# A change to a kernel

A Trainium2 kernel in Tile. Each change is traced through the code before it is run; then its result is given, and at the end why.

## The inputs

From the reference program:

~~~python
D_MODEL = 2048
BATCH = 1
SEQ = 512
DEPTH = 1
N_META = 16
MIX_WIDTH = D_MODEL
SSM_WIDTH = MIX_WIDTH // 2
ATTN_WIDTH = MIX_WIDTH - SSM_WIDTH
SSM_GROUP_CH = 16
SSM_GROUPS = SSM_WIDTH // SSM_GROUP_CH
SSM_STATE = 64
ATTN_HEAD_DIM = 64
ATTN_HEADS = ATTN_WIDTH // ATTN_HEAD_DIM
Q_BLOCK = 128
D_FF = (11 * D_MODEL) // 4
CONV_W = 3
IN_PROJ = SSM_WIDTH + 3 * ATTN_WIDTH
RMS_EPS = 1e-6
DT_MIN = 1e-3
DT_MAX = 1e-1
kernel_name = "hymba_s5_stickbreak_convffn"
_first_inputs = setup_inputs
_narrow_inputs = setup_inputs
~~~

The reference program's inputs, by name, type and shape:

~~~text
x: float32 [1, 512, 2048]
meta_tokens: float32 [16, 2048]
norm_mix_g: float32 [1, 2048]
w_in: float32 [1, 2048, 4096]
ssm_lambda_re: float32 [1, 64, 64]
ssm_lambda_im: float32 [1, 64, 64]
ssm_log_dt: float32 [1, 64]
ssm_b_re: float32 [1, 64, 64, 16]
ssm_b_im: float32 [1, 64, 64, 16]
ssm_c_re: float32 [1, 64, 16, 64]
ssm_c_im: float32 [1, 64, 16, 64]
ssm_d: float32 [1, 64, 16]
w_glu: float32 [1, 1024, 1024]
b_glu: float32 [1, 1024]
g_ssm_out: float32 [1, 1024]
g_attn_out: float32 [1, 1024]
w_out: float32 [1, 2048, 2048]
norm_ffn_g: float32 [1, 2048]
w_up: float32 [1, 2048, 11264]
conv_w: float32 [1, 3, 11264]
conv_b: float32 [1, 11264]
w_down: float32 [1, 5632, 2048]
norm_final_g: float32 [2048]
~~~

## The kernel

This version passes the check below. Parts that the changes do not touch are left out, as marked.

~~~python
import math
from contextlib import ExitStack
import numpy as np
import concourse.bass as bass
import concourse.tile as tile
from concourse import mybir
from concourse._compat import with_exitstack
F32 = mybir.dt.float32
F32R = mybir.dt.float32r
BF16 = mybir.dt.bfloat16
I32 = mybir.dt.int32
U32 = mybir.dt.uint32
AF = mybir.ActivationFunctionType
ALU = mybir.AluOpType
PSUM = bass.MemoryType.PSUM
DRAM = bass.MemoryType.DRAM
P = 128
D = 2048
NM = 16
SEQ = 512
L = NM + SEQ
T0 = 14
LT = L - T0
KT = D // P
DFF = 5632
NF = DFF // P
EPS = 1e-6
NC4 = L // 4
NEG = -1.0e30
PERIOD = 1600.0
PERATT = 900.0
SLACK = 3
PERX = 1100.0
HOLD = True
MIR = 60
LAGS = (2, 4, 6)
V_GMIX, V_GSSM, V_GATT, V_GFFN, V_GFIN, V_BGLU, V_CB = 0, 16, 24, 32, 48, 64, 72
V_CW = V_CB + 2 * NF
V_N = V_CW + 6 * NF
ORD = [o for p in range(8) for o in (p, p + 8)]
PROD = ("11", "s1", "s2", "s4", "s3", "12", "22")
NEEDS = {"11": ("11",), "s1": ("s1",), "s2": (), "s4": ("12",), "s3": ("s3",), "12": ("12",), "22": ("22",)}
BLOCKS = {"11": ("11",), "12": ("12",), "22": ("22",), "s1": ("21", "22"), "s3": ("21", "11")}
SUMS = {"s2": ("s1", "11"), "s4": ("s2", "12")}
READS = {x: [n for n in SUMS if x in SUMS[n]] + ["split"] for x in PROD}
ND = 6
def build(tc, io, nslots=67, manual=True):
    nc = tc.nc
    ctx = ExitStack()
    with ctx:
        if manual:
            ctx.enter_context(tc.manual_schedule())
        cst = ctx.enter_context(tc.tile_pool(name="cst", bufs=1))
        wp = ctx.enter_context(tc.tile_pool(name="wp", bufs=3))
        sl = ctx.enter_context(tc.tile_pool(name="sl", bufs=nslots))
        psd = ctx.enter_context(tc.tile_pool(name="psd", bufs=3, space=PSUM))
        psz = ctx.enter_context(tc.tile_pool(name="psz", bufs=4, space=PSUM))
        psy = ctx.enter_context(tc.tile_pool(name="psy", bufs=1, space=PSUM))
        dram = ctx.enter_context(tc.tile_pool(name="dram", bufs=1, space=DRAM))
        phase = [None, None]
        def open_phase(name):
            if phase[0] is not None:
                phase[1].__exit__(None, None, None)
            phase[0] = None
            if name:
                phase[1] = tc.tile_pool(name=name, bufs=2)
                phase[0] = phase[1].__enter__()
        def small(shape, tag, dt=F32, bufs=1):
            uid[0] += 1
            return phase[0].tile(list(shape), dt, tag=tag, bufs=bufs, name=f"{tag}_{uid[0]}")
        V, S, G, PE = nc.vector, nc.scalar, nc.gpsimd, nc.tensor
        uid = [0]
        def slot(shape, dt=F32):
            uid[0] += 1
            return sl.tile(list(shape), dt, tag="s", name=f"s{uid[0]}")
        table = [None]
        def act(out, in_, func, **kw):
            if func in (AF.Exp, AF.Ln):
                if table[0] != "explog":
                    S.preload_act_table_set("natural_log_exp_and_others")
                table[0] = "explog"
            elif func not in (AF.Abs, AF.Square, AF.Copy, AF.Identity):
                table[0] = func
            S.activation(out, in_, func, **kw)
        def tt(e, out, a, b, op):
            e.tensor_tensor(out, a, b, op=op)
        def mul(e, out, a, b):
            e.tensor_tensor(out, a, b, op=ALU.mult)
        def add(e, out, a, b):
            e.tensor_tensor(out, a, b, op=ALU.add)
        def sub(e, out, a, b):
            e.tensor_tensor(out, a, b, op=ALU.subtract)
        vec = cst.tile([P, V_N], F32, name="vec")
        def vcol(off, j):
            return vec[:, off + j : off + j + 1]
        consts = cst.tile([P, 2, P], F32, name="consts")
        ident = consts[:, 0, :]
        ones = consts[:, 1, :]
        identb = cst.tile([P, P], BF16, name="identb")
        mask0 = cst.tile([P, P], BF16, name="mask0")
        mask = cst.tile([P, P], BF16, name="mask")
        mask5 = cst.tile([64, 16], F32, name="mask5")
        steady = cst.tile([P, L], F32, name="steady")
        epsc = cst.tile([P, 1], F32, name="epsc")
        def make_consts():
            G.memset(steady, 1.0)
            S.copy(identb, ident)
            for m, base in ((mask0, 12), (mask, 0)):
                t = slot([P, P])
                G.memset(t, 0.0)
                f = slot([P, P])
                G.affine_select(f, t, pattern=[[-1, P]], compare_op=ALU.is_ge, fill=NEG, base=base, channel_multiplier=1)
                S.copy(m, f)
            nc.sync.dma_start(mask5, io["mask5"])
        win_t = lambda c: [io["w_in"][c - 3][:, 8 * i : 8 * i + 8, :] for i in range(2)]
        plan, resident = [], set()
        plan += [io["w_in0"][i] for i in range(6)]
        for j in range(3, 8):
            plan += win_t(j)
        for un in range(4):
            for base in (16, 24, 8):
                for p in range(2):
                    plan += win_t(base + 2 * un + p)
        plan += [io["w_glu"][j] for j in range(8)]
        plan += [io["w_out"][o][:, 0:8, :] for o in range(KT)]
        plan += [io["w_out"][o][:, 8:16, :] for o in ORD]
        plan += [(f, n) for f in range(NF) for n in PROD]
        plan += [io["w_down"][c, o] for c in range(ND) for o in range(KT)]
        for o in range(8):
            plan.append(io["w_down4"][0, o])
            resident.add(len(plan))
            plan.append(io["w_down4"][1, o])
        wraw, wsp, done = {}, {}, set()
        pos = [0]
        group, ssum = {}, {}
        def fetch(i):
            if not i < len(plan) or i in done or i in wraw:
                return
            if isinstance(plan[i], tuple):
                f, n = plan[i]
                g = group.setdefault(f, {})
                for blk in NEEDS[n]:
                    if blk in g:
                        continue
                    if blk[0] == "1":
                        g[blk] = wp.tile([P, 8, P], F32, tag="raw", name=f"wu{f}_{blk}")
                    elif blk == "s1":
                        g[blk] = phase[0].tile([P, 8, P], F32, tag="S", bufs=3, name=f"wu{f}_{blk}")
                    else:
                        g[blk] = phase[0].tile([P, 8, P], F32, tag="raw2", bufs=2, name=f"wu{f}_{blk}")
                    for r, k in enumerate(BLOCKS[blk]):
                        x = 8 * (int(k[1]) - 1)
                        src = io["w_up"][f if k[0] == "1" else NF + f][:, x : x + 8, :]
                        if r == 0:
                            nc.sync.dma_start(g[blk], src)
                        else:
                            nc.gpsimd.dma_start(g[blk], src, accum_op=ALU.add)
                return
            n = plan[i].shape[1]
            raw = wp.tile([P, 8, P], F32, tag="raw", name=f"wr{i}")
            for r in [slice(0, 3), slice(3, 8)] if i == 0 else [slice(0, n)]:
                nc.sync.dma_start(raw[:, r], plan[i][:, r])
            wraw[i] = raw
        def prep(i):
            if not i < len(plan) or i in done or i in ssum:
                return
            fetch(i)
            if not isinstance(plan[i], tuple):
                return
            f, n = plan[i]
            g = group[f]
            def total(a, b):
                uid[0] += 1
                t = phase[0].tile([P, 8, P], F32, tag="S", bufs=3, name=f"S{uid[0]}")
                add(V, t, a, b)
                return t
# ... lines 177 to 181 left out
        def used(f, x, by):
            left = group[f].setdefault("left", {k: set(v) for k, v in READS.items()})
            left[x].discard(by)
            if not left[x]:
                del group[f][x], left[x]
            if not left:
                del group[f]
        whi_of = {}
        def split_hi(i):
            if not i < len(plan) or i in done or i in whi_of:
                return
            prep(i)
            raw = ssum[i] if i in ssum else wraw[i]
            n = 8 if i in ssum else plan[i].shape[1]
            hi = wp.tile([P, 8, P], F32R, tag="whi", name=f"wh{i}")
            for r in [slice(0, 3), slice(3, 8)] if i == 0 else [slice(0, n)]:
                S.copy(hi[:, r], raw[:, r])
            whi_of[i] = hi
        def split_lo(i):
            if not i < len(plan) or i in done:
                return
            split_hi(i)
            done.add(i)
            n = 8
            if i in ssum:
                raw = ssum.pop(i)
                used(*plan[i], "split")
            else:
                raw = wraw.pop(i)
                n = plan[i].shape[1]
            hi = whi_of.pop(i)
            lo = wp.tile([P, 8, P], F32R, tag="wlo", name=f"wl{i}")
            for r in [slice(0, 3), slice(3, 8)] if i == 0 else [slice(0, n)]:
                sub(V, lo[:, r], raw[:, r], hi[:, r].bitcast(F32))
            wsp[i] = (hi, lo)
        def split_w(i):
            if i < len(plan) and i not in done and i not in wsp:
                if i in resident:
                    fetch(i)
                    raw = wraw.pop(i)
                    done.add(i)
                    parts = ([], [])
                    for x in range(2):
                        hi, lo = slot([P, 4, P], F32R), slot([P, 4, P], F32R)
                        S.copy(hi, raw[:, 4 * x : 4 * x + 4, :])
                        sub(V, lo, raw[:, 4 * x : 4 * x + 4, :], hi.bitcast(F32))
                        for y in range(4):
                            parts[0].append(hi[:, y, :])
                            parts[1].append(lo[:, y, :])
                    wsp[i] = parts
                    return
                split_lo(i)
        def next_w():
            i = pos[0]
            pos[0] += 1
            split_w(i)
            split_w(i + 1)
            return wsp.pop(i)
        def ahead():
            split_w(pos[0] + 1)
            fetch(pos[0] + 2)
            fetch(pos[0] + 3)
        lanes = []
        credit = [0.0]
        period = [PERIOD]
        hold = [False]
        def step():
            for g in list(lanes[0]):
                if next(g, "end") == "end":
                    lanes[0].remove(g)
            if not lanes[0]:
                lanes.pop(0)
        def pulse(ns):
            if hold[0]:
                return
            credit[0] += ns
            while credit[0] >= period[0]:
                credit[0] -= period[0]
                if lanes:
                    step()
        def drain():
            while lanes:
                step()
        def mm3(ps, whi, wlo, xhi, xlo, start, stop, **kw):
            PE.matmul(ps, whi, xhi, start=start, stop=False, **kw)
            PE.matmul(ps, whi, xlo, start=False, stop=False, **kw)
            PE.matmul(ps, wlo, xhi, start=False, stop=stop, **kw)
        def bank(shape, pool=psd, tag="d"):
            uid[0] += 1
            return pool.tile(list(shape), F32, tag=tag, name=f"{tag}{uid[0]}")
        turn = [0]
        def dbank(shape):
            turn[0] += 1
            if len(lanes) != 2 or (turn[0] > 2 and turn[0] % 4 != 2):
                return bank(shape)
            return bank(shape, psz, "z") if turn[0] == 2 else bank(shape, psy, "y")
        def dense(kts, halves, evac, mid=None, cut=lambda x, a, b: x[:, a:b]):
            n = len(kts)
            widths = [int(np.prod(cut(kts[0][0], a, b).shape[1:])) for a, b in halves]
            pss = [dbank([P, x]) for x in widths]
            for k in range(0, n, 8):
                w = next_w()
                for i, (a, b) in enumerate(halves):
                    for j in range(8):
                        xh, xl = kts[k + j]
# ... lines 287 to 295 left out
        def rms(*args, **kw):
            for _ in rms_steps(*args, **kw):
                pass
        def rms_steps(out, acc, parts, width, pool=(psy, "y"), last=()):
            n = range(len(parts))
            lo = parts[0][0]
            v, y, t = [[x[:, a - lo : b - lo] for a, b in parts] for x in [slot([P, 528]) for _ in range(3)]]
            for i, (a, b) in enumerate(parts):
                ps = bank([P, b - a], *(pool if i == 0 or pool[0] is psd else (psz, "z")))
                PE.matmul(ps, ones, acc[:, a:b], start=True, stop=not last)
                for x in last:
                    PE.matmul(ps, ones, x, start=False, stop=x is last[-1])
                act(t[i], ps, AF.Ln, bias=epsc, scale=1.0 / width)
                V.tensor_scalar(v[i], ps, 1.0 / width, EPS, op0=ALU.mult, op1=ALU.add)
                ps = None
            yield
            for i in n:
                act(y[i], t[i], AF.Exp, scale=-0.5)
            yield
            for i in n:
# ... lines 316 to 321 left out
        def rstd_tile():
            uid[0] += 1
            return cst.tile([P, 528], F32, tag="rstd", bufs=2, name=f"rstd{uid[0]}")
        def acc_square(acc, first, x, n):
            if first:
                act(acc[:, :n], x, AF.Square)
            else:
                q = slot([P, 528])
                act(q[:, :n], x, AF.Square)
                add(G, acc[:, :n], acc[:, :n], q[:, :n])
        def split_high(x, g, n):
            hi, lo = slot([P, n], F32R), slot([P, n], F32R)
            S.mul(hi, x, g)
            return (hi, lo), (lo, x, g, hi)
        def split_low(lo, x, g, hi):
            V.scalar_tensor_tensor(lo, x, g, hi.bitcast(F32), op0=ALU.mult, op1=ALU.subtract)
        def split(x, g=None, n=528):
            hi = slot([P, n], F32R)
            lo = slot([P, n], F32R)
            if g is None:
                S.copy(hi, x)
                sub(V, lo, x, hi.bitcast(F32))
            else:
                S.mul(hi, x, g)
                V.scalar_tensor_tensor(lo, x, g, hi.bitcast(F32), op0=ALU.mult, op1=ALU.subtract)
            return hi, lo
        def ssm_params(sp):
# ... lines 349 to 359 left out
            def new():
                return small([P, 32], "p", bufs=24)
            def ts(a, s1, o1, s2=None, o2=None):
                r = new()
                if o2 is None:
                    e.tensor_scalar(r, a, s1, None, op0=o1)
                else:
                    e.tensor_scalar(r, a, s1, s2, op0=o1, op1=o2)
                return r
            def t2(a, b, op):
                r = new()
                e.tensor_tensor(r, a, b, op=op)
                return r
            def stt(a, s, b, o1, o2):
                r = new()
                e.scalar_tensor_tensor(r, a, s, b, op0=o1, op1=o2)
                return r
            MAGIC = 12582912.0
            def rint(a, scale):
                r = ts(a, scale, ALU.mult, MAGIC, ALU.add)
                return ts(r, MAGIC, ALU.subtract)
# ... lines 381 to 394 left out
            M, A, SU = ALU.mult, ALU.add, ALU.subtract
# ... lines 396 to 441 left out
            AK = small([P, 2, 5, 32], "AK")
# ... lines 443 to 463 left out
            def cmul_small(o, a, b):
                t1 = small([P, 2, 32], "c1", bufs=2)
                t2_ = small([P, 2, 32], "c2", bufs=2)
                mul(e, t1, a[:, 0:1, :].to_broadcast([P, 2, 32]), b)
                mul(e, t2_, a[:, 1:2, :].to_broadcast([P, 2, 32]), b)
                sub(e, o[:, 0, :], t1[:, 0, :], t2_[:, 1, :])
                add(e, o[:, 1, :], t1[:, 1, :], t2_[:, 0, :])
# ... lines 471 to 475 left out
            def newc():
                return small([P, 2, 32], "cw", bufs=11)
            def csq(a):
                o = newc()
                cmul_small(o, a, a)
                return o
# ... lines 482 to 533 left out
            AR = small([P, 2, 4, 32], "AR")
# ... lines 535 to 543 left out
            PB = [slot([P, 4, P]) for _ in range(2)]
            HB = [slot([P, 4, P]) for _ in range(4)]
            BB = [slot([P, 4, P]) for _ in range(2)]
            TB = slot([P, 4, P])
# ... lines 548 to 551 left out
        udram = dram.tile([8, 4, 32, 4, NC4], F32, name="udram")
        ydram = dram.tile([8, 4, 32, 4, NC4], F32, name="ydram")
        uready = [0]
        SP, BT = {}, {}
        def ssm_lane():
            open_phase("ssm")
            yield from ssm_params(SP)
            yield from ssm_prep(0, SP)
            for _ in range(SLACK):
                yield
            for j in range(8):
                while uready[0] <= j:
                    yield
                yield from ssm_main(j, SP, ssm_prep(j + 1, SP) if j < 7 else iter(()))
            open_phase(None)
        halves = [slice(0, 64), slice(64, 128)]
        loaded = {}
        def chunks_in(j):
            if j not in loaded:
                loaded[j] = slot([P, 4, NC4])
                nc.sync.dma_start(loaded[j], udram[j].rearrange("s x q c -> (s x) q c"))
            return loaded[j]
        def ssm_prep(j, sp):
            q0 = 4 * j
            qs = slice(q0, q0 + 4)
            P0, P1 = sp["P0"], sp["P1"]
            BT[j] = bt = {}
            E = [slot([P, 4, NC4]) for _ in range(2)]
            def outer(t, ax):
                return t[:, :, qs].rearrange("p n q -> p q n").unsqueeze(ax).to_broadcast([P, 4, 6, 12])
            def v4(t):
                return t.rearrange("p q (a b) -> p q a b", b=12)
            def rotation(c):
                ta, tb = slot([P, 4, 72]), slot([P, 4, 72])
                mul(V, v4(ta), outer(P1[0], 3), outer(P0[c], 2))
                mul(V, v4(tb), outer(P1[1], 3), outer(P0[1 - c], 2))
                tt(V, E[c][:, :, MIR:], ta, tb, ALU.subtract if c == 0 else ALU.add)
            def mirror(c):
                act(E[c][:, :, MIR - 1 :: -1], E[c][:, :, MIR + 1 : 2 * MIR + 1], AF.Copy, scale=1.0 - 2.0 * c)
            full = [P, 4, 4, 16]
            def blk(t):
                return [
                    t[64 * x : 64 * x + 64].rearrange("p q (s i h) -> p s q i h", s=4, i=2)[:, :, :, x, :] for x in range(2)
                ]
            def cplx(c, a, b):
                t = [small([P, 256], "x", bufs=8).rearrange("p (s q h) -> p s q h", q=4, h=16) for i in range(2)]
                mul(V, t[0], a[0], b[c])
                mul(V, t[1], a[1], b[1 - c])
                tt(V, t[0], t[0], t[1], ALU.subtract if c == 0 else ALU.add)
                return t[0]
            def place(t, out):
                for hf, r in enumerate(halves):
                    S.copy(blk(out)[hf], t[r])
            def place_b(c):
                for x, r in enumerate(halves):
                    b = sp["bbar"][c][r, qs, :]
                    act(blk(BB[c])[x], b.unsqueeze(1).to_broadcast([64, 4, 4, 16]), AF.Copy, scale=1.0 - 2.0 * c)
            PB, HB, BB = sp["PB"], sp["HB"][j % 2], sp["BB"]
            rep = lambda t: t[:, qs, :].unsqueeze(1).to_broadcast(full)
# ... lines 611 to 617 left out
            Dk = slot([P, 4, NC4])
            S.copy(Dk[:, :, 1:], sp["mag4"][:, qs].unsqueeze(2).to_broadcast([P, 4, NC4 - 1]))
            G.memset(Dk[:, :, 0:1], 0.0)
            yield
# ... lines 622 to 636 left out
        def ssm_main(j, sp, ahead):
            q0 = 4 * j
            bt = BT.pop(j)
            E, Dk, HB = bt["E"], bt["Dk"], bt["HB"]
            PB, BB, TB = sp["PB"], sp["BB"], sp["TB"]
            U = chunks_in(j)
            GT = []
            for c in range(2):
                ps = bank([P, 4, P], psz, "z")
                for q in range(4):
                    PE.transpose(ps[:, q, :], PB[c][:, q, :], ident)
                g = slot([P, 4, P])
                S.copy(g, ps)
                GT.append(g)
            ps = bank([P, 4, P], psz, "z")
            for q in range(4):
                for c in range(2):
                    PE.matmul(
                        ps[:, q, :], BB[c][:, q, :], HB[c][:, q, :],
                        start=q == 0 and c == 0, stop=q == 3 and c == 1, skip_group_check=True,
                    )
            next(ahead, None)
            yield
            Vc = [slot([P, 4, NC4]) for _ in range(2)]
            for c in range(2):
                for x in range(2):
                    pv = bank([P, 2, NC4], psz, "z")
                    for q in range(2):
                        PE.matmul(
                            pv[:, q, :], GT[c][:, 2 * x + q, :], U[:, 2 * x + q, :],
                            start=q == 0, stop=q == 1, skip_group_check=True,
                        )
                    act(Vc[c][:, 2 * x : 2 * x + 2, :], pv, AF.Copy, scale=1.0 - 2.0 * c)
                if c == 0:
                    for s in range(4):
                        r = slice(32 * s, 32 * s + 32)
                        S.copy(TB[r, :, 32 * s :], ps[r, :, 0 : P - 32 * s])
            next(ahead, None)
            yield
# ... lines 676 to 687 left out
            yield
            sub(V, Vc[0], t[0], t[1])
            add(V, Vc[1], t[2], t[3])
            yield
            W = [slot([P, 4, NC4]) for _ in range(2)]
# ... lines 693 to 713 left out
            add(V, St[0][:, :, 1:], t[0][:, :, :n1], t[1][:, :, :n1])
            sub(V, St[1][:, :, 1:], t[2][:, :, :n1], t[3][:, :, :n1])
            yield
            next(ahead, None)
            yield
            next(ahead, None)
            yield
            del loaded[j]
            if uready[0] > j + 1:
                chunks_in(j + 1)
            for _ in ahead:
                pass
            Y = slot([P, 4, NC4])
            for x in range(2):
                ps = bank([P, 2, NC4], psz, "z")
                for q in range(2):
                    qq = 2 * x + q
                    PE.matmul(ps[:, q, :], TB[:, qq, :], U[:, qq, :], start=q == 0, stop=False, skip_group_check=True)
                    PE.matmul(ps[:, q, :], HB[0][:, qq, :], St[0][:, qq, :], start=False, stop=False, skip_group_check=True)
                    PE.matmul(ps[:, q, :], HB[1][:, qq, :], St[1][:, qq, :], start=False, stop=q == 1, skip_group_check=True)
                act(Y[:, 2 * x : 2 * x + 2, :], ps, AF.Gelu_apprx_tanh)
            nc.sync.dma_start(ydram[j].rearrange("t x q c -> (t x) q c"), Y)
            yield
        qkv = dram.tile([3, 8, P, L], F32, name="qkv")
        QT, KTS, VT = 0, 1, 2
        qkv_ready = [0]
        yatt = [None] * 8
        ydone = dram.tile([8, P, LT], F32, name="ydone")
        def at_tile(n, m):
            return small([P, 528], "at", bufs=6)[:n, :m]
        class Unit:
            def __init__(self, u):
                self.u = u
                self.ks, self.qs, self.vts = [], [], []
                self.st, self.yps = {}, {}
            def load(self, what):
                return_ = []
                for p in range(2):
                    t = slot([P, L])
                    a = 12 if what == QT else 0
                    nc.sync.dma_start(t[:, a:], qkv[what, 2 * self.u + p, :, a:])
                    return_.append(t)
                return return_
            def loads(self):
                self.kf, self.qf, self.vf = self.load(KTS), self.load(QT), self.load(VT)
            def prep(self):
                kf, qf, vf = self.kf, self.qf, self.vf
                self.vf = None
                for t in kf:
                    self.ks.append(split(t))
                yield
                for p in range(2):
                    dct = {}
                    hi, lo = slot([P, 500], F32R), slot([P, 500], F32R)
                    S.copy(hi, qf[p][:, 13:513])
                    sub(V, lo, qf[p][:, 13:513], hi.bitcast(F32))
                    dct["Q"] = (hi, lo)
                    hl = [small([P, 4, 16], "qt", F32R, bufs=8) for x in range(2)]
                    for x in hl:
                        G.memset(x.bitcast(U32), 0)
                    for i in range(2):
                        r = slice(64 * i, 64 * i + 64)
                        S.copy(hl[0][r, 2 * p + i, :], qf[p][r, 512:528])
                        sub(V, hl[1][r, 2 * p + i, :], qf[p][r, 512:528], hl[0][r, 2 * p + i, :].bitcast(F32))
                    dct["T"] = hl
                    self.qs.append(dct)
                    yield
                for v in vf:
                    vt = slot([P, 4, P])
                    vt4 = small([16, P], "vt4", bufs=4)
                    ps = bank([P, 4, P], psz, "z")
                    for t in range(4):
                        PE.transpose(ps[:, t, :], v[:, P * t : P * t + P], ident)
                    S.copy(vt, ps)
                    ps = bank([16, P], psz, "z")
                    PE.transpose(ps, v[:, 512:528], ident)
                    S.copy(vt4, ps)
                    self.vts.append((vt, vt4))
                    yield
                for p in range(2):
                    yatt[2 * self.u + p] = slot([P, LT])
            chunks = [(13, 116), (129, 128), (257, 128), (385, 128)]
            items = [(0, (0, 1, 2, 3)), (1, (0, 1)), (1, (2, 3))] + [(j, (x,)) for j in (2, 3) for x in range(4)] + [None]
            def stage_a(self, it):
                if it is None:
                    n, m = 64, L
                    z = slot([P, L])[:64]
                    for x in range(2):
                        b = bank([64, 264], psz, "z")
                        for p in range(2):
                            (kh, kl), (qh, ql) = self.ks[p], self.qs[p]["T"]
                            for i_, (kk, qq) in enumerate(((kh, qh), (kl, qh), (kh, ql))):
                                PE.matmul(
                                    b, qq.rearrange("p h q -> p (h q)"), kk[:, 264 * x : 264 * x + 264],
                                    start=p == 0 and i_ == 0, stop=p == 1 and i_ == 2,
                                )
                        if x == 0:
                            S.copy(z[:, :264], b)
                        else:
                            S.copy(z[:, 264:512], b[:, :248])
                            add(V, z[:, 512:], b[:, 248:], mask5)
                    z = [z]
                else:
                    j, hs = it
                    a, n = self.chunks[j]
                    k = P * (j + 1)
                    m = len(hs) * k
                    if hs[0] % 2 == 0:
                        lead, nh = (mask0, 2) if j == 0 else (mask, 1)
                        zs = [bank([P, nh, k], psz, "z")[:n] for _ in range(2)]
                        for b in zs:
                            PE.matmul(
                                b[:, :, k - P :], identb[:, :n], lead.unsqueeze(1).to_broadcast([P, nh, P]),
                                start=True, stop=False, skip_group_check=True,
                            )
                        for p in (0, 1) if j == 0 else (hs[0] // 2,):
                            (kh, kl), (qh, ql) = self.ks[p], self.qs[p]["Q"]
                            for i_, (qq, kk, o) in enumerate(
                                ((self.qf[p], self.kf[p], a),) if j == 0 else ((qh, kh, a - 13), (qh, kl, a - 13), (ql, kh, a - 13))
                            ):
                                for i in range(2):
                                    r = slice(64 * i, 64 * i + 64)
                                    PE.matmul(
                                        zs[i][:, p if j == 0 else 0, :], qq[r, o : o + n], kk[r, :k],
                                        start=False, stop=p == 1 if j == 0 else i_ == 2, skip_group_check=True,
                                    )
                        if j > 1:
                            self.second = zs.pop()
                    else:
                        zs = [self.second]
                    if j == 0:
                        self.kf = self.qf = None
                    z = [b.rearrange("p h k -> p (h k)") for b in zs]
                t = at_tile(n, m)
                w = m // len(z)
                for x, b in enumerate(z):
                    act(t[:, w * x : w * x + w], b, AF.Abs)
                act(t, t, AF.Exp, scale=-1.0)
                act(t, t, AF.Ln, bias=1.0)
                self.st[it] = z, t, n, m
            def stage_a2(self, it):
                z, t, n, m = self.st[it]
                c = at_tile(n, m)
                w = m // len(z)
                for x, b in enumerate(z):
                    r = slice(w * x, w * x + w)
                    V.scalar_tensor_tensor(t[:, r], b, 0.0, t[:, r], op0=ALU.max, op1=ALU.add)
                w = m if it is None else m // len(it[1])
                for x in range(0, m, w):
                    V.tensor_tensor_scan(
                        c[:, x : x + w][:, ::-1], steady[:n, :w], t[:, x : x + w][:, ::-1], 0.0, op0=ALU.mult, op1=ALU.add
                    )
                w = m // len(z)
                for x, b in enumerate(z):
                    r = slice(w * x, w * x + w)
                    sub(V, c[:, r], b, c[:, r])
                self.st[it] = c
            def stage_b(self, it):
                c = self.st[it]
                if it is None:
                    b = bank([P, 5, 64], psz, "z")
                    w = at_tile(P, 320).rearrange("p (t q) -> p t q", t=5)
                    for t in range(5):
                        k = min(P, L - P * t)
                        PE.transpose(b[:k, t, :], c[:, P * t : P * t + k], ident[:64, :64])
                    act(w[:, :4], b[:, :4], AF.Exp)
                    act(w[:16, 4], b[:16, 4], AF.Exp)
                    self.st[it] = w.rearrange("p t (h q) -> p t h q", h=4)
                    return
                j, hs = it
                n = self.chunks[j][1]
                nb = len(hs) * (j + 1)
                b = bank([P, nb, n], psz, "z")
                for x in range(nb):
                    PE.transpose(b[:, x, :], c[:, P * x : P * x + P], ident[:n, :n])
                w = slot([P, nb, n])
                act(w, b, AF.Exp)
                self.st[it] = w
            def stage_c(self, it):
                y = yatt[2 * self.u : 2 * self.u + 2]
                if it is None:
                    w = self.st.pop(it)
                    yp = bank([P, 2, 16], psy, "y")
                    for t in range(5):
                        m = P if t < 4 else L - 4 * P
                        for p in range(2):
                            vv = self.vts[p][0][:, t, :] if t < 4 else self.vts[p][1]
                            for i in range(2):
                                PE.matmul(
                                    yp[64 * i : 64 * i + 64, p, :], vv[:m, 64 * i : 64 * i + 64], w[:m, t, 2 * p + i, :],
                                    start=t == 0 and p == 0, stop=t == 4, skip_group_check=True,
                                )
                    for p in range(2):
# ... lines 907 to 913 left out
                for x in self.items[:-1]:
                    if x in self.st and x[0] == j and x[1][-1] <= hs[-1]:
                        w = self.st.pop(x)
                        for g, hd in enumerate((0, 2, 1, 3) if j == 0 else x[1]):
                            ws[hd] = w[:, (j + 1) * g : (j + 1) * (g + 1), :]
                if hs[0] < 2:
                    self.yps[j] = bank([P, 2, n], psy, "y")
                yp = self.yps[j]
                for p in sorted({hd // 2 for hd in ws}):
                    for t in range(j + 1):
                        for i in range(2):
                            PE.matmul(
                                yp[64 * i : 64 * i + 64, p, :], self.vts[p][0][:, t, 64 * i : 64 * i + 64], ws[2 * p + i][:, t, :],
                                start=t == 0 and p == 0, stop=t == j, skip_group_check=True,
                            )
                if hs[-1] == 3:
                    e = max(T0 - a, 0)
                    for p in range(2):
                        V.tensor_copy(y[p][:, a + e - T0 : a - T0 + n], yp[:, p, e:])
                    del self.yps[j]
            def stage_d(self, it):
                for j in (2 * self.u, 2 * self.u + 1):
                    if j == 0:
                        acc_a.append(slot([P, 528]))
                    acc_square(acc_a[0], j == 0, yatt[j], LT)
                    if self.u < 3:
                        nc.sync.dma_start(ydone[j], yatt[j])
                        yatt[j] = None
        acc_a, ya = [], [None] * 8
        HT = [(0, 258), (258, 514)]
        def att_lane():
# ... lines 945 to 949 left out
            def tick(n):
                for _ in range(n):
                    for f, it in todo.pop(now[0], []):
                        f(it)
                    now[0] += 1
                    yield
            nxt = None
            for u in range(4):
                while qkv_ready[0] <= u:
                    yield from tick(1)
                un, nxt = nxt, None
                if un is None:
                    un = Unit(u)
                    un.loads()
                    yield from tick(4)
                for _ in un.prep():
                    yield from tick(1)
                for n, it in enumerate(un.items):
                    if n > 5 and nxt is None and u < 3 and qkv_ready[0] > u + 1:
                        nxt = Unit(u + 1)
                        nxt.loads()
                    un.stage_a(it)
                    for lag, f in ((A2, un.stage_a2), (B, un.stage_b), (C, un.stage_c)) + (((C + 2, un.stage_d),) if it is None else ()):
                        todo.setdefault(now[0] + lag, []).append((f, it))
                    yield from tick(2)
            for j in range(6):
                yatt[j] = slot([P, LT])
                nc.sync.dma_start(yatt[j], ydone[j])
            while todo:
                yield from tick(1)
            yield from tick(2)
            rs = rstd_tile()
            yield from rms_steps(rs, acc_a.pop(), HT, 1024)
            last = None
            for j in (6, 7, 0, 1, 2, 3, 4, 5):
                yield
                mul(V, yatt[j], yatt[j], rs[:, :LT])
                if last:
                    split_low(*last)
                ya[j], last = split_high(yatt[j], vcol(V_GATT, j), LT)
            split_low(*last)
            open_phase("ffn")
        lanes.append([ssm_lane()])
        lanes.append([att_lane()])
        HF = [(0, 264), (264, 528)]
        HQ = [(12, 270), (270, 528)]
        accx = slot([P, 528])
        xg, xraw = [], []
        def load_x(k):
            x = slot([P, L])
            nc.sync.dma_start(x, io["xT"][k])
            xraw.append(x)
        def split_x(k):
            xg.append(split(xraw[k], vcol(V_GMIX, k), L))
        def square_x(k):
            if k == 0:
                act(accx[:, :L], xraw[k], AF.Square)
            else:
                q = slot([P, 528])
                act(q[:, :L], xraw[k], AF.Square)
                add(V, accx[:, :L], accx[:, :L], q[:, :L])
            xraw[k] = None
        G.memset(epsc, EPS)
        act(cst.tile([P, 1], F32, name="warm"), epsc, AF.Square)
        load_x(0)
        nc.sync.dma_start(vec, io["vec"])
        fetch(0)
        load_x(1)
        load_x(2)
        fetch(1)
        load_x(3)
        load_x(4)
        fetch(2)
        for k in range(5, 11):
            load_x(k)
        nc.sync.dma_start(consts, io["consts"])
        split_x(0)
        split_w(0)
        split_x(1)
        fetch(3)
        for k in range(11, KT):
            load_x(k)
        banks = [bank([P, 264], *pl) for pl in [(psd, "d")] * 3 + [(psz, "z")] * 3]
        us = [slot([P, 4, NC4]) for _ in range(3)]
        w = None
        rstd = rstd_tile()
        for k in range(KT):
            for j in range(3):
                i = 3 * k + j
                if i % 8 == 0:
                    w = next_w()
                for x, (a, b) in enumerate(HF):
                    xh, xl = xg[k]
                    mm3(banks[2 * j + x], w[0][:, i % 8, :], w[1][:, i % 8, :], xh[:, a:b], xl[:, a:b], k == 0, k == KT - 1)
                if i % 8 == 4:
                    ahead()
                if j < 2 and len(xg) < min(KT, 2 * k + 4):
                    split_x(len(xg))
                if j and 6 <= k < 14:
                    square_x(2 * (k - 6) + j - 1)
# ... lines 1050 to 1056 left out
        def evac_u(j, u, ps, a, b):
            uv = u.rearrange("p s c -> p c s")[:, a // 4 : b // 4, :]
            mul(V, uv, ps.rearrange("p (c s) -> p c s", s=4), rstd[:, a:b].rearrange("p (c s) -> p c s", s=4))
            if b == L:
                nc.sync.dma_start(udram[j].rearrange("s x q c -> (x q) s c"), u)
                uready[0] = j + 1
        for j in range(3):
            for x, (a, b) in enumerate(HF):
                evac_u(j, us[j], banks[2 * j + x], a, b)
        us = banks = None
# ... lines 1067 to 1070 left out
        def ready_y(k, i):
            if k == 0 and i == 0:
                for j in range(8):
                    y = slot([P, 4, NC4])
                    nc.sync.dma_start(y, ydram[j].rearrange("t x q c -> (x q) t c"))
                    yraw.append(y)
            elif k == 0:
                xg[:8] = [None] * 8
            else:
                for j in range(4 * i, 4 * i + 4):
                    hi, lo = slot([P, 4, NC4], F32R), slot([P, 4, NC4], F32R)
                    S.copy(hi, yraw[j])
                    sub(V, lo, yraw[j], hi.bitcast(F32))
                    ys.append((hi, lo))
                if i:
                    xg.clear()
        for un in range(4):
            for what, base in ((KTS, 16), (VT, 24), (QT, 8)):
                for p in range(2):
                    t = slot([P, L])
                    def evac(ps, a, b):
                        if what == QT:
                            V.scalar_tensor_tensor(t[:, a:b], ps, 0.125, rstd[:, a:b], op0=ALU.mult, op1=ALU.mult)
                        else:
                            mul(V, t[:, a:b], ps, rstd[:, a:b])
                    hf = HQ if what == QT else HF
                    hold[0] = (un, what, p) == (3, QT, 1)
                    dense(xg, hf, evac, ready_y if (un, what, p) == (3, QT, 1) else None)
                    nc.sync.dma_start(qkv[what, 2 * un + p, :, hf[0][0] :], t[:, hf[0][0] :])
            qkv_ready[0] = un + 1
        HG = [(0, 2), (2, 4)]
        accs = slot([P, 528])
        y2 = []
        hold[0] = True
        for j in range(8):
            sg = slot([P, 4, NC4 - 2])
            yy = slot([P, L])
            yr = yraw[j]
            yraw[j] = None
            y2.append((slot([P, LT], F32R), slot([P, LT], F32R)))
            def gate(ps, a, b):
                act(sg[:, a:b, :], ps.rearrange("p (t c) -> p t c", t=2), AF.Sigmoid, bias=vcol(V_BGLU, j))
                mul(V, yy[:, 8:].rearrange("p (c t) -> p t c", t=4)[:, a:b, :], yr[:, a:b, 2:], sg[:, a:b, :])
            dense(ys, HG, gate, cut=lambda x, a, b: x[:, a:b, 2:])
            for a, b in [(T0, L)] if j < 7 else [(T0, 272), (272, L)]:
                r = slice(a - T0, b - T0)
                S.mul(y2[j][0][:, r], yy[:, a:b], vcol(V_GSSM, j))
                V.scalar_tensor_tensor(
# ... lines 1119 to 1124 left out
        def ssm_done(o, t):
            x = slot([P, LT])
            nc.sync.dma_start(x, io["xT"][o][:, T0:])
            add(G, t, t, x)
            h.append(t)
        rs = rstd_tile()
        for o in range(KT):
            t = slot([P, LT])
            def evac(ps, a, b):
                if o < 2:
                    S.copy(t[:, a:b], ps)
                else:
                    mul(V, t[:, a:b], ps, rs[:, a:b])
# ... lines 1138 to 1149 left out
        HX = 258
        hres = dram.tile([KT, P, LT], F32, name="hres")
        X = {n: [None] * 8 for n in PROD}
        xg, T1 = {}, {}
        def x_scaled(o):
            nc.gpsimd.dma_start(hres[o], h[o])
            xg[o] = slot([P, LT])
            S.mul(xg[o], h[o], vcol(V_GFFN, o))
            h[o] = None
        def x_sum(p, n):
            n1, n2 = slice(0, HX), slice(LT - HX, LT)
            b1, b2 = xg[p], xg[p + 8]
            if n in ("11", "12", "s4"):
                return {"11": b1[:, n1], "12": b2[:, n1], "s4": b2[:, n2]}[n]
            x = slot([P, HX])
            if n == "s1":
                sub(V, x, b1[:, n1], b1[:, n2])
                T1[p] = x
            elif n == "s2":
                V.scalar_tensor_tensor(x, T1[p], -1.0, b2[:, n2], op0=ALU.mult, op1=ALU.subtract)
                T1[p] = x
            elif n == "s3":
                sub(V, x, b2[:, n2], b1[:, n2])
            else:
                V.scalar_tensor_tensor(x, T1.pop(p), -1.0, b2[:, n1], op0=ALU.mult, op1=ALU.subtract)
            return x
        def x_hi(p, n):
            x, t = x_sum(p, n), slot([P, 2, HX], F32R)
            S.copy(t[:, 0, :], x)
            X[n][p] = (t[:, 0, :], t[:, 1, :])
            return x, t
        def x_lo(x, t):
            sub(V, t[:, 1, :], x, t[:, 0, :].bitcast(F32))
        EARLY = 5
        def x_lane():
# ... lines 1185 to 1198 left out
        ncw = cst.tile([P, 3 * NF], F32, name="ncw")
        S.mul(ncw, vec[:, V_CW + 3 * NF : V_CW + 6 * NF], -1.0)
        lanes.append([x_lane()])
        for o in ORD:
            dense(ya, HT, lambda ps, a, b: add(V, h[o][:, a:b], h[o][:, a:b], ps))
# ... lines 1204 to 1211 left out
        fact = dram.tile([NF, P, SEQ], F32, name="fact")
        queue = []
        def conv(src, w, bias):
            c = slot([P, SEQ])
            yield lambda: act(c, src[:, 2:514], AF.Identity, bias=bias, scale=w[2])
            yield lambda: V.scalar_tensor_tensor(c, src[:, 1:513], w[1], c, op0=ALU.mult, op1=ALU.add)
            yield lambda: V.scalar_tensor_tensor(c, src[:, 0:512], w[0], c, op0=ALU.mult, op1=ALU.add)
            return c
        def gated(f, rg, rv):
            yield lambda: mul(V, rg, rg, rstd_f[:, :LT])
            g = yield from conv(rg, [vcol(V_CW, 3 * f + x) for x in range(3)], vcol(V_CB, f))
            yield lambda: mul(V, rv[:, HX:], rv[:, HX:], rstd_f[:, HX:LT])
            s = slot([P, SEQ])
            yield lambda: act(s, g, AF.Silu)
            v = yield from conv(rv, [ncw[:, 3 * f + x : 3 * f + x + 1] for x in range(3)], vcol(V_CB, NF + f))
            yield lambda: mul(V, s, s, v)
            yield lambda: nc.gpsimd.dma_start(fact[f], s)
        def later(n):
            while n and queue:
                x = next(queue[0], None)
                if x is None:
                    queue.pop(0)
                else:
                    x()
                    n -= 1
        def copy(ps, n):
            t = slot([P, HX])[:, :n]
            S.copy(t, ps)
            return t
        fs, fraw = {}, {}
        h[:] = [None] * KT
        def load_f(f):
            if f < NF:
                fraw[f] = slot([P, SEQ])
                nc.sync.dma_start(fraw[f], fact[f])
        def split_f(f):
            if f < NF:
                fs[f] = split(fraw.pop(f), None, SEQ)
        def load_h(o):
            if o < KT:
                h[o] = slot([P, LT])
                nc.sync.dma_start(h[o], hres[o])
# ... lines 1254 to 1320 left out
        def preload():
            S.preload_act_table_set("natural_log_exp_and_others")
            table[0] = "explog"
# ... lines 1324 to 1365 left out
        def finals(e, x, r, a):
            ot = slot([P, 2, 256])
            for i in range(2):
                mul(e, ot[:, i, :], h[2 * x + i][:, a + 2 : a + 258], r)
            rows = slice(2 * x * P, 2 * x * P + 2 * P)
            nc.sync.dma_start(io["out"][rows, a : a + 256].rearrange("(i p) t -> p i t", i=2), ot)
        def finish():
            yield from rms_steps(rz, accz, [(0, 256)], D)
            for x in range(8):
                finals(V, x, rz[:, :256], 0)
                yield
# ... lines 1377 to 1412 left out
def layout(x, meta_tokens, norm_mix_g, w_in, ssm_lambda_re, ssm_lambda_im, ssm_log_dt, ssm_b_re, ssm_b_im,
# ... lines 1414 to 1419 left out
    def blocks(w, cols=None, rows=None):
        if cols is not None:
            w = w[:, cols]
        if rows is not None:
            w = w[rows]
        k, n = w.shape
        return ac(w.reshape(k // P, P, n // P, P).transpose(2, 1, 0, 3))
# ... lines 1427 to 1439 left out
    vec = np.zeros((P, V_N), f)
    def put(off, v):
        vec[:, off : off + v.size // P] = v.reshape(-1, P).T
# ... lines 1443 to 1450 left out
    a["vec"] = vec
    def st(v):
        return v.reshape((32, 2) + v.shape[1:]).transpose((1, 2, 0) + tuple(range(3, v.ndim + 1))).reshape((P, 32) + v.shape[2:])
    ldt = np.repeat(ssm_log_dt[0][:, None], 64, 1)
# ... lines 1455 to 1462 left out
    a["mask5"] = np.tile(np.where(kk[None] < kk[:, None], 0.0, NEG), (4, 1)).astype(f)
    a["consts"] = ac(np.stack([np.eye(P, dtype=f), np.ones((P, P), f)], 1))
    return {k: v.astype(f, copy=False) for k, v in a.items()}
def kernel(**inputs):
    import concourse.bacc as bacc
    from concourse.bass_utils import run_bass_kernel_spmd
    arrays = layout(**{k: np.asarray(v) for k, v in inputs.items()})
    nc = bacc.Bacc("TRN2", target_bir_lowering=False, num_devices=1)
    io = {k: nc.dram_tensor(k, v.shape, F32, kind="ExternalInput").ap() for k, v in arrays.items()}
    io["out"] = nc.dram_tensor("out", (D, SEQ), F32, kind="ExternalOutput").ap()
    with tile.TileContext(nc) as tc:
        build(tc, io)
    r = run_bass_kernel_spmd(nc, [arrays], core_ids=[0])
    return np.ascontiguousarray(r.results[0]["out"].T)[None]
~~~

## The check

Each version is built for the chip and then run in the instruction-level simulator with its race detector on. The run must end, and the outputs must be finite and agree with the reference within bounds. A version can fail by a data race, a semaphore race, a deadlock, NaN or inf, wrong values, a read of memory that it has not written, or a refusal by the build. The simulator fills memory that was never written with NaN and refuses most reads of bytes that still belong to an earlier tile. Tile gives a tile its slot at its first write; tiles of one tag take their slots in the order in which the code first writes them, while other ready work may be reordered; a deadlock over slots is found when the kernel is built.

## Change 1, to the kernel above

~~~diff
--- before.py
+++ after.py
@@ -745,7 +745,7 @@
             def __init__(self, u):
                 self.u = u
                 self.ks, self.qs, self.vts = [], [], []
-                self.st, self.yps = {}, {}
+                self.st, self.yps, self.zs = {}, {}, []
             def load(self, what):
                 return_ = []
                 for p in range(2):
@@ -812,7 +812,6 @@
                         else:
                             S.copy(z[:, 264:512], b[:, :248])
                             add(V, z[:, 512:], b[:, 248:], mask5)
-                    z = [z]
                 else:
                     j, hs = it
                     a, n = self.chunks[j]
@@ -837,36 +836,30 @@
                                         zs[i][:, p if j == 0 else 0, :], qq[r, o : o + n], kk[r, :k],
                                         start=False, stop=p == 1 if j == 0 else i_ == 2, skip_group_check=True,
                                     )
-                        if j > 1:
-                            self.second = zs.pop()
-                    else:
-                        zs = [self.second]
+                        z = None
+                        for x, b in enumerate(zs):
+                            if z is None or j > 1:
+                                z = slot([P, 528])[:n, :m]
+                                self.zs.append(z)
+                            S.copy(z[:, nh * k * x : nh * k * (x + 1)] if j < 2 else z, b.rearrange("p h k -> p (h k)"))
+                    z = self.zs.pop(0)
                     if j == 0:
                         self.kf = self.qf = None
-                    z = [b.rearrange("p h k -> p (h k)") for b in zs]
                 t = at_tile(n, m)
-                w = m // len(z)
-                for x, b in enumerate(z):
-                    act(t[:, w * x : w * x + w], b, AF.Abs)
+                act(t, z, AF.Abs)
                 act(t, t, AF.Exp, scale=-1.0)
                 act(t, t, AF.Ln, bias=1.0)
                 self.st[it] = z, t, n, m
             def stage_a2(self, it):
                 z, t, n, m = self.st[it]
                 c = at_tile(n, m)
-                w = m // len(z)
-                for x, b in enumerate(z):
-                    r = slice(w * x, w * x + w)
-                    V.scalar_tensor_tensor(t[:, r], b, 0.0, t[:, r], op0=ALU.max, op1=ALU.add)
+                V.scalar_tensor_tensor(t, z, 0.0, t, op0=ALU.max, op1=ALU.add)
                 w = m if it is None else m // len(it[1])
                 for x in range(0, m, w):
                     V.tensor_tensor_scan(
                         c[:, x : x + w][:, ::-1], steady[:n, :w], t[:, x : x + w][:, ::-1], 0.0, op0=ALU.mult, op1=ALU.add
                     )
-                w = m // len(z)
-                for x, b in enumerate(z):
-                    r = slice(w * x, w * x + w)
-                    sub(V, c[:, r], b, c[:, r])
+                sub(V, c, z, c)
                 self.st[it] = c
             def stage_b(self, it):
                 c = self.st[it]
@@ -1010,10 +1003,13 @@
                 add(V, accx[:, :L], accx[:, :L], q[:, :L])
             xraw[k] = None
         G.memset(epsc, EPS)
+        nc.scalar.dma_start(vec, io["vec"])
+        load_x(0)
+        fetch(0)
         act(cst.tile([P, 1], F32, name="warm"), epsc, AF.Square)
-        load_x(0)
-        nc.sync.dma_start(vec, io["vec"])
-        fetch(0)
+        ps = bank([P, 264])
+        for i in range(9):
+            PE.matmul(ps, steady[:, :P], steady[:, :264], start=True, stop=True)
         load_x(1)
         load_x(2)
         fetch(1)
~~~

### Trace

1. The diff, hunk by hunk.
 - `Unit.__init__` adds `self.zs = []`, a Python list.
 - `stage_a`, last item: `z = [z]` goes, so `z` stays one [64, 528] SBUF view.
 - `stage_a`, other items: each score bank (tag "z", pool `psz`) is copied by ScalarE into a new SBUF tile of tag "s". `self.second` goes and `self.zs.pop(0)` comes in. `Abs` now reads SBUF.
 - `stage_a2`: the `max` + add and the final subtract each become one VectorE instruction over all m columns.
 - Start of the program: the load of `vec` moves to the ScalarE queue and ahead of `load_x(0)`. A bank `ps` of tag "d" is taken, and nine matmuls read `steady[:, :P]` and `steady[:, :264]`.

2. `self.zs`, run by hand for j = 0. The item is (0, (0,1,2,3)), with a = 13, n = 116, k = 128 and m = 4 * 128 = 512. `nh` is 2, and there are two banks `zs` of [116, 2, 128]. On trip x = 0, `z is None` holds, so a [P, 528] slot is cut to [116, 512], appended, and columns 0:256 are written. On x = 1, `z` is set and j > 1 is false, so columns 256:512 of the same tile are written. `pop(0)` returns that tile and the list is empty. All 512 columns are written before `act(t, z, AF.Abs)` reads them. The head order 0, 2, 1, 3 is that of the old two-bank list, and `stage_c` unpacks `(0, 2, 1, 3) if j == 0`.

3. j = 1, items (0,1) and (2,3): k = 256, m = 512, nh = 1. Both have an even `hs[0]`, so each enters the block and makes one tile, with columns 0:256 and 256:512 coming from heads `hs[0]` and `hs[0] + 1`. Each call appends one and pops one.

4. j = 3, the last of the single-head items: k = 512, m = 512, n = 128. For hs = (0,), both trips satisfy `j > 1`, so two tiles are appended, each filled whole by `S.copy(... else z, ...)`. `pop(0)` gives the tile of head 0. For hs = (1,), the block is skipped and `pop(0)` gives head 1. Items (2,) and (3,) repeat this, and j = 2 does the same at m = 384. Could the list run dry or hand over a wrong head? Each even head appends two and each even or odd head pops one, in order, so it does not.

5. The item `None`: z is [64, 528], n = 64, m = 528. Columns 0:264 and 264:512 are copied from PSUM, and 512:528 come from the add with `mask5`. `t` is `at_tile(64, 528)`. The shapes of `z`, `t` and `c` agree in `stage_a2` for every item, and `len(z)` is no longer used in the printed lines. `self.second` has no reader left in the printed lines, though part of `stage_c` is left out.

6. Operand rules for the new accesses. ScalarE reads PSUM and writes fp32 SBUF in the copy, which is legal. VectorE now takes `z` and `t`, both from SBUF and both starting at partition 0, so the hang that the Trainium skill describes for two SBUF inputs in different quadrants cannot arise from them. In place on `t` is element for element, as before.

7. Slot pressure: every score item now holds a further slot of tag "s" (2112 bytes per partition, within the present slot maximum) until `stage_a2`. At most two or three are alive at once per unit given the lag, but `att_lane`'s values of that lag and the users of many other slots are left out, so the total out of 67 cannot be formed. This remains open.

8. `nc.scalar.dma_start(vec, io["vec"])` is a plain load, and the Trainium skill lists ScalarE as an engine that can issue such DMAs. The first printed reader of `vec` is `split_x(0)`, later in the code, and Tile orders it behind the load.

9. The matmuls: `PE.matmul(ps, steady[:, :P], steady[:, :264], start=True, stop=True)`. Shapes: stationary [128, 128], moving [128, 264], output [128, 264] fp32, 1056 bytes, inside one 2 KiB bank. All nine use `start=True` on one bank and are in order on TensorE. Legal in form.

10. Who writes `steady` before these reads? The tile is made by `steady = cst.tile([P, L], F32, name="steady")`, which writes nothing. The only printed writer is `G.memset(steady, 1.0)`, the first line of `make_consts()`. The question is therefore where `make_consts()` is called, since its call is in no printed line.

11. The place can be bounded. From `G.memset(epsc, EPS)` to the end of the first matmul loop's printed part, the code is given whole up to the gap at 1050, and holds no call. `make_consts` itself runs `S.copy(identb, ident)`, and `ident` is `consts[:, 0, :]`, whose load `nc.sync.dma_start(consts, io["consts"])` stands after `load_x(5)` to `load_x(10)`, hence after the matmuls. A call above the matmuls would itself read `consts` unwritten in the version that passes. The call must therefore come after that load, which puts it at or past the gap at 1050.

12. Could a gap higher up hold another writer of `steady`? Those gaps lie inside the bodies of `prep`, `dense`, `rms_steps`, `ssm_params`, `ssm_prep`, `ssm_main`, `stage_c` and `att_lane`, or run into the start of such definitions. The lanes are generators that first advance in `step()`, which does not run before the new matmuls. Nothing printed between `cst.tile(... name="steady")` and the matmuls executes a write to it.

13. Consequence: the first of the nine matmuls reads 128 x 264 fp32 of `steady` ahead of its first write. Dependencies follow code order, so the later `G.memset` is ordered behind the matmuls as a write after a read, not ahead of them. The tile has not even been given a slot by a write. In the simulator those bytes were never written. The result in `ps` is never used, so no output would turn NaN by it; the read itself is the fault.

14. The bank `ps`: tag "d" has 3 buffers, and `banks` asks for three more, so the third must reuse the bank of `ps`. The name `ps` is not cleared in the code that follows, whereas the kernel elsewhere writes `ps = None` and `us = banks = None`. Whether a live name delays release under `manual_schedule` is not shown, so a deadlock here is possible but not established.

15. Weighing: the score copies in attention check out by index. Slot pressure and the lingering `ps` stay uncertain. The read of `steady` before any write is certain on every schedule, as the only `memset` must follow the `consts` load. The forecast is failure by a read of unwritten memory; a deadlock over the "d" bank is second.

Verdict before the run: it reads memory that it has not written, or goes out of bounds (chance of passing: 4 in 100).

### Result

The version read memory that it had not written, or went out of bounds.

~~~text
RuntimeError: Attempt to read data for sbuf tensor steady_83 (id: 12) accessed memory that's uninitialized
~~~

## Trying a fix

Steps 10 to 13 of the trace found this fault: tensor `steady_83` is the tile `steady`, which the nine added matmuls read before its `G.memset(steady, 1.0)`. The repair moves that memset ahead of them; moving all of `make_consts()` would instead read `consts` before its load.

~~~diff
--- before.py
+++ after.py
@@ -104,5 +104,4 @@
         epsc = cst.tile([P, 1], F32, name="epsc")
         def make_consts():
-            G.memset(steady, 1.0)
             S.copy(identb, ident)
             for m, base in ((mask0, 12), (mask, 0)):
@@ -1004,4 +1003,5 @@
             xraw[k] = None
         G.memset(epsc, EPS)
+        G.memset(steady, 1.0)
         nc.scalar.dma_start(vec, io["vec"])
         load_x(0)
~~~

The memset covers all 528 columns and now precedes the matmuls in code order, so Tile makes them wait for it; later scans read the same ones. No tile is added. The first run reached a simulator read, and slot deadlocks are found at build, so the bank `ps` and the new score slots probably fit. What remains is a later numerical or read fault in the attention change, whose indices check out. Chance of passing: 88 in 100.

The patched version passed the check.

The run confirms the patch for the build and the simulator; it was not run on a chip. It cures the fault: the nine matmuls now wait for a real fill, and every part of the change stays. Another mend, not run here, would give the matmuls a tile of their own with a memset above them.

## Why change 1 failed

The rule comes from the check: the bytes that a matmul multiplies must be written before they are read, and Tile orders conflicting accesses as the code writes them, so a fill that stands later is ordered behind the read and cannot serve it. Before the change, the printed reader of `steady` was `V.tensor_tensor_scan(...)` in the attention lane, which advances only through `step()`, likely after the left-out call that filled the tile.

On a chip (not run) no wrong output is expected from the failing version. No printed line reads this `ps`, and the Trainium skill's PSUM page says a `first_mm` write overwrites, so stale products would not reach `banks`, whose groups begin with start at `k == 0`. The scans would follow the later fill.

The trace in hindsight. Steps 10 to 13 decided it, with step 11 bounding the unseen call of `make_consts()` by the `consts` load. Step 1 is wrong that each score bank is copied into a new SBUF tile: for j = 0 and j = 1 the two banks share one tile, as steps 2 and 3 work out. Step 7 needs care in "every score item now holds a further slot": `items` has 12 entries, and the last, `None`, already took `slot([P, L])`, so 11 are affected. Its "two or three are alive at once" was a guess: `LAGS = (2, 4, 6)` is printed, but the lines of `att_lane` that set `A2` are left out.

The patched version keeps the score copies, the ScalarE load of `vec` and the uncleared `ps`, so its pass settles steps 7 and 14 for the build and the simulator: 67 slots suffice, and three "d" banks do not deadlock.

To carry over. When a read of an existing tile is added, or moved up, find the write that fills the bytes it reads and check that it stands above the read in the order in which the code runs. Warm-up matmuls on a constant tile are one case. If the fill is in a helper, bound the helper's call by the other tiles it reads.
